# A change to a kernel

A Trainium2 kernel in raw Bass. Each change is traced through the code before it is run; then its result is given, and at the end why.

## The inputs

From the reference program:

~~~python
D_MODEL = 1024
BATCH = 1
SEQ = 256
DEPTH = 2
CHUNK = 64
Q_BLOCK = 128
HEAD_DIM = 64
N_HEADS_FOX = 6
N_HEADS_SB = 5
N_HEADS_DSA = 5
W_FOX = N_HEADS_FOX * HEAD_DIM
W_SB = N_HEADS_SB * HEAD_DIM
W_DSA = N_HEADS_DSA * HEAD_DIM
KV_LATENT = 128
N_IDX_HEADS = 4
IDX_DIM = 64
TOPK_MAX = 256
ROPE_THETA = 500000.0
ROPE_DIM = HEAD_DIM // 4
D_FF = 2816
N_BRANCH = 3
EPS = 1e-6
D_IN = 3 * W_FOX + N_HEADS_FOX + 3 * W_SB + W_DSA + KV_LATENT + N_IDX_HEADS * IDX_DIM + IDX_DIM + N_IDX_HEADS + N_BRANCH * D_MODEL
SWA_Q_HEADS = 8
SWA_KV_HEADS = 2
SWA_WINDOW = 128
MOBA_HEADS = 8
MOBA_BLOCK = 256
MOBA_TOPK = 3
MOBA_Q_CHUNK = 32
D_FF_2 = 4 * D_MODEL
ROPE_THETA_2 = 10000.0
NORM_EPS = 1e-6
NEG_INF = -1e30
SWA_Q_W = SWA_Q_HEADS * HEAD_DIM
SWA_KV_W = SWA_KV_HEADS * HEAD_DIM
MOBA_W = MOBA_HEADS * HEAD_DIM
IN_SPLITS = [SWA_Q_W, SWA_KV_W, SWA_KV_W, MOBA_W, MOBA_W, MOBA_W, D_MODEL, D_MODEL]
IN_W = int(sum(IN_SPLITS))
_drawn_inputs = setup_inputs
def setup_inputs(seed=0):
    out = dict(first_inputs(seed))
    for name, value in second_inputs(seed + 1).items():
        if name != "x":
            out[name + "_2"] = value
    return out
def setup_inputs(seed=0):
    import zlib
    import numpy as np
    out = dict(_drawn_inputs(seed))
    spreads = {}
    factors = {'g_kv_latent': 7.096,
     'g_idx_k': 3.031,
     'g_ffn2': 4.048,
     'g_final': 2.805,
     'rms_mix_2': 8.0,
     'q_norm_swa_2': 8.0,
     'k_norm_swa_2': 8.0,
     'q_norm_moba_2': 8.0,
     'k_norm_moba_2': 8.0,
     'swa_sinks_2': 8.0}
    for name, (base, spread) in spreads.items():
        noise = np.random.default_rng([zlib.crc32(name.encode()), seed]).standard_normal(out[name].shape)
        drawn = base * np.exp(spread * noise) if base else spread * noise
        out[name] = __import__('jax').numpy.asarray(drawn.astype(out[name].dtype))
    for name, factor in factors.items():
        out[name] = (out[name] * factor).astype(out[name].dtype)
    return out
~~~

## The kernel

This version passes the check below. Parts that the changes do not touch are left out, as marked.

~~~python
from contextlib import ExitStack
import numpy as np
import concourse.bass as bass
from concourse import mybir
ALU = mybir.AluOpType
ACT = mybir.ActivationFunctionType
AX = mybir.AxisListType
F32 = mybir.dt.float32
F32R = mybir.dt.float32r
I32 = mybir.dt.int32
P = 128
SEQ, D, LAYERS = 256, 1024, 2
# ... lines 13 to 22 left out
FF1 = 2816 // P
# ... lines 24 to 32 left out
TA, TB = 16, 8
# ... lines 34 to 40 left out
SLOTS1 = [(16, 8)] * FF1 + PROJ1 + GATE1 + UP1 + OUT + [(16, 8)] * FF1
# ... lines 42 to 60 left out
def parts_before(slots, kind, n):
    return sum(1 for s in slots[:n] if s[kind])
class LayerSems:
    def __init__(self, sem, parity):
# ... lines 65 to 67 left out
        self.hi_ready = [one("high_a_ready"), one("high_b_ready")]
# ... lines 69 to 121 left out
class Walk:
    def __init__(self, slots, n0, count, group, groups_before):
        self.tiles = [(n, kind, i, i == slots[n][kind] - 1)
                      for n in range(n0, n0 + count) for kind in (0, 1) for i in range(slots[n][kind])]
# ... lines 126 to 128 left out
        for e in range(group - 1, len(self.tiles), group):
            n, kind, _, end = self.tiles[e]
            if end:
                self.mark.append(("ab"[kind], parts_before(slots, kind, n + 1)))
# ... lines 133 to 136 left out
class Count:
    def __init__(self, eng, sem):
        self.eng, self.sem, self.n, self.loop = eng, sem, 0, None
    def value(self):
        return self.n if self.loop is None else self.loop + self.n
# ... lines 142 to 154 left out
    before = chain.n if chain else 0
# ... lines 156 to 167 left out
assert (FF1 - 7) // 2 == ADA_CHUNKS - 1
# ... lines 169 to 196 left out
def build(nc, a):
    with ExitStack() as ctx:
        start = 16512
        at = [start]
        def put(name, shape, dt=F32, where=None):
            size = int(np.prod(shape[1:])) * 4
            off = at[0] if where is None else where
            t = nc.alloc_sbuf_tensor_at(name, shape, dt, offset=off)
            if where is None:
                at[0] = off + (size + 31) // 32 * 32
            return t
        raw = [put(f"raw_{'ab'[k]}", [P, 2, (TA, TB)[k] * P]) for k in range(2)]
        whi = [put(f"weights_high_{'ab'[k]}", [P, 2, (TA, TB)[k] * P], F32R) for k in range(2)]
        wlo = [put(f"weights_low_{'ab'[k]}", [P, 2, (TA, TB)[k] * P], F32R) for k in range(2)]
# ... lines 211 to 297 left out
        lo_ready = [sem("low_a_ready"), sem("low_b_ready")]
# ... lines 299 to 311 left out
        def now():
            return sets[layer_at[0] % 2]
# ... lines 314 to 318 left out
        segments = {
            1: [("ffn_a", FF1), ("proj", 8), ("gate", 8), ("up", 3), ("out", 3), ("ffn_b", FF1)],
            2: [("proj", 6), ("gate", 6), ("up", 3), ("out", 3), ("ffn", FF2)],
        }
        SL = {1: SLOTS1, 2: SLOTS2}
        def landed_before(blk, kind, parity):
            return LAYERS * sum(1 for n, s in enumerate(SLOTS1) if s[kind] and n % 2 == parity) if blk == 2 else 0
        def per_layer(blk, kind, parity):
            return sum(1 for n, s in enumerate(SL[blk]) if s[kind] and n % 2 == parity)
        def lo_before(blk, kind):
            return LAYERS * parts_before(SLOTS1, kind, len(SLOTS1)) if blk == 2 else 0
        @block.sync
        def _(sp):
# ... lines 332 to 340 left out
            for blk in (1, 2):
                slots = SL[blk]
                for l in range(LAYERS):
                    n0 = 0
                    for name, count in segments[blk]:
                        def load(j, p, n0=n0, name=name):
                            static = isinstance(j, int)
                            for kind in (0, 1):
                                tiles = slots[n0 + j][kind] if static else slots[n0][kind]
                                if not tiles:
                                    continue
                                if not static:
                                    before = parts_before(slots, kind, n0) + j - 1
                                else:
                                    before = parts_before(slots, kind, n0 + j - 1) if n0 + j else -1
                                sp.wait_ge(lo_ready[kind], l * parts_before(slots, kind, len(slots))
                                           + before + (lo_before(blk, kind) + 2))
                                src = a[f"w{blk}_{name}_{'ab'[kind]}"]
                                sp.dma_start(raw[kind][:, p, 0:tiles * P],
# ... lines 360 to 365 left out
                            with sp.Fori(0, count // 2 - 1) as i:
                                for u in range(2):
                                    load(i * 2 + 2 + u, (n0 + u) % 2)
                        else:
                            for j in range(count):
                                load(j, (n0 + j) % 2)
                        n0 += count
            enter_layer(2 * LAYERS - 1)
            for t in range(NT):
                for h in range(2):
                    sp.wait_ge(now().x_ready, 9 + 2 * t + h)
                    sp.dma_start(a["out"][t * P:(t + 1) * P, h * 512:(h + 1) * 512],
                                 x[:, t, h * 512:(h + 1) * 512]).then_inc(out_done, 16)
            sp.wait_ge(out_done, 64)
        @block.gpsimd
        def _(pool):
            pool.sem_inc(lo_ready[0], 2)
            pool.sem_inc(lo_ready[1], 2)
            def ada_loads(l, f):
                for h in range(2):
                    if l and f == 0:
                        pool.wait_ge(last_layer_sems().ada_half[h], 2 * ADA_CHUNKS)
                    elif f:
                        pool.wait_ge(now().ada_half[h], ADA_CHUNKS)
                    pool.dma_start(ada_w[:, h, :, :], a["w2_ada"][l, f * ADA_CHUNKS, h]).then_inc(ada_in[h], 16)
                with pool.Fori(1, ADA_CHUNKS) as c:
                    for h in range(2):
                        pool.wait_ge(now().ada_half[h], c + f * ADA_CHUNKS)
                        pool.dma_start(ada_w[:, h, :, :],
                                       a["w2_ada"][l, c + f * ADA_CHUNKS, h]).then_inc(ada_in[h], 16)
            def load_parameters(k):
                blk, l = k // LAYERS + 1, k % LAYERS
                width = P1_END if blk == 1 else P2_END
                pool.dma_start(par[k % 2][:, 0:width], a[f"params{blk}"][l]).then_inc(params_in[k % 2], 16)
            def retire_last_layer(k, blk):
                if blk == 1:
                    pool.wait_ge(now().act_ready, 2)
                else:
                    pool.wait_ge(now().proj_copied, 8)
                pool.sem_clear(last_layer_sems().numbers)
                pool.sem_inc(layer_open, 1)
                if k + 1 < 2 * LAYERS:
                    load_parameters(k + 1)
            def turn_modulation(n):
                pool.wait_ge(ada_copied, n + 1)
                pool.dma_start(ada_rows_out[n].rearrange("(r c) -> r c", c=SEQ), ada_row[:, :]).then_inc(ada_stored, 16)
                pool.wait_ge(ada_stored, 16 * (n + 1))
                half = MOD // 2
# ... lines 414 to 419 stand in the diff
                enter_layer(k)
                blk, l = k // LAYERS + 1, k % LAYERS
                if blk == 1:
                    ada_loads(l, 0)
                if k:
# ... lines 425 to 431 stand in the diff
        def await_next_layer(eng, n0):
            if n0 and 0 < layer_at[0] < 2 * LAYERS - 1:
                eng.wait_ge(layer_open, layer_at[0])
        def turn_list(blk, order):
            return [[(i, source(blk, i), 64 if (blk, i) == (1, 6) else P) for i in pair] for pair in order]
        def source(blk, i):
            if blk == 1:
                if i < 2:
                    return lambda t: tok1[:, t, 3, P + i * P:P + (i + 1) * P]
                if i < 4:
                    return lambda t: dup1[:, t, i - 2, :]
                c = (i - 4) * P
                return lambda t: tok1[:, t, 2, c:min(c + P, DSA * HD)]
            if 4 <= i < 6:
                return lambda t: dup2[:, t, i - 4, :]
            c = i * P if i < 4 else 768 + (i - 6) * P
            return lambda t: tok2[:, t, c:c + P]
        TURNS = {1: turn_list(1, [(0, 1), (2, 3), (4, 5), (6,)]),
                 2: turn_list(2, [(0, 1), (4, 5), (2, 3), (6, 7), (10, 11), (8, 9), (12, 13)])}
        TURNED = {1: lambda i: (tt1[:, i, :], SCALE if i >= 4 else 1.0),
                  2: lambda i: (tt2[:, i, :], SCALE if i < 4 or 6 <= i < 10 else 1.0)}
        TOKENS = {1: {("ckv", 0): 2, ("turn", 0): 3, ("turn", 1): 5, ("turn", 2): 5, ("turn", 3): 5},
                  2: {("turn", h): 1 if h < 3 else 2 for h in range(7)}}
        PREP = ("ckv", "kv", "turn", "idx")
        G_AT = {1: Walk(SLOTS1, FF1 + 8, 8, KD, Walk(SLOTS1, FF1 + 4, 4, KD, 4).groups_after).groups_after,
                2: Walk(SLOTS2, 6, 6, KD, 6).groups_after}
        @block.tensor
        def _(pe):
            state = {}
            def mm3(out, l_hi, l_lo, r_hi, r_lo, start, stop):
                pe.matmul(out, l_hi, r_hi, start=start, stop=False, skip_group_check=True)
                pe.matmul(out, l_hi, r_lo, start=False, stop=False, skip_group_check=True)
                return pe.matmul(out, l_lo, r_hi, start=False, stop=stop, skip_group_check=True)
            def wait_part(l, blk, kind, n):
                slots = SL[blk]
                count = n if not isinstance(n, int) else parts_before(slots, kind, n + 1) - 1
                pe.wait_ge(lo_ready[kind], l * parts_before(slots, kind, len(slots))
                           + lo_before(blk, kind) + count + 3)
            def wait_ffn_part(l, blk, kind, n0, j):
                slots = SL[blk]
                pe.wait_ge(lo_ready[kind], l * parts_before(slots, kind, len(slots))
                           + lo_before(blk, kind) + parts_before(slots, kind, n0) + j + 3)
            def ada_rows(l, n0):
                sems = now()
                def sums():
                    pe.wait_ge(sems.ada_lo_ready, 1 if n0 == 0 else 2)
                    out = ps[0:ADA_ROWS, ADA_BANK, 0:SEQ]
# ... lines 479 to 512 left out
            def feed_forward(l, blk, n0, tiles, gates, extra={}):
                state.setdefault("gated", 0)
                g0 = state["gated"]
                def gate_up(j, p):
# ... lines 517 to 519 left out
                    for m in range(gates):
                        for k in range(KD):
# ... lines 522 to 527 left out
                            if isinstance(j, int) and j == tiles - 1:
                                last_mm = mm3(ps[:, bank, 0:SEQ], whi[0][:, p, c:c + P], wlo[0][:, p, c:c + P],
                                              hhi[:, k, :], hlo[:, k, :], k == 0, k == KD - 1)
                                continue
                            pe.matmul(ps[:, bank, :], whi[0][:, p, c:c + P],
                                      hboth[:, k, :, :].rearrange("p a b -> p (a b)"),
                                      start=k == 0, stop=False, skip_group_check=True)
                            last_mm = pe.matmul(ps[:, bank, SEQ:2 * SEQ], wlo[0][:, p, c:c + P], hhi[:, k, :],
                                                start=False, stop=k == KD - 1, skip_group_check=True)
                    last_mm.then_inc(now().used[0], 1)
                def down(j, p, first_tile, last_tile):
                    wait_ffn_part(l, blk, 1, n0, j)
                    pe.wait_ge(now().gated_ready, g0 + j + 1)
                    for t in range(NT):
                        for h in range(2):
                            last_mm = mm3(ps[:, 4 + 2 * t + h, :], ghi[:, p, t * P:(t + 1) * P],
                                          glo[:, p, t * P:(t + 1) * P],
                                          whi[1][:, p, h * 512:(h + 1) * 512], wlo[1][:, p, h * 512:(h + 1) * 512],
# ... lines 546 to 549 left out
                def step(j, p, turn):
# ... lines 551 to 553 left out
                    if turn is None and j in extra:
# ... lines 555 to 559 left out
            def enter(l, blk, tile):
                n, kind, i, end = tile
# ... lines 562 to 568 left out
            def weight(tile):
                n, kind, i, _ = tile
                return whi[kind][:, n % 2, i * P:(i + 1) * P], wlo[kind][:, n % 2, i * P:(i + 1) * P]
# ... lines 572 to 580 left out
            def project_turned(l, blk, walk, count, copied_before):
                for g in range(count):
                    bank = (g + copied_before) % ROW_BANKS
                    pe.wait_ge(now().proj_copied, g + copied_before + 1 - ROW_BANKS)
                    for k in range(KD):
# ... lines 586 to 592 left out
                        m = mm3(ps[:, bank, 0:SEQ], whi[kind][:, n % 2, c:c + P], wlo[kind][:, n % 2, c:c + P],
# ... lines 594 to 598 left out
            def project_rows(l, blk, n0, pairs, pairs_before):
                for pair in range(pairs_before, pairs_before + pairs):
                    for kind in (0, 1):
                        w = (512, 256)[kind]
                        for half in range(2):
                            n = n0 + 2 * (pair - pairs_before) + half
                            wait_part(l, blk, kind, n)
                            for t in range(NT):
# ... lines 607 to 611 left out
                                for i in range(KD // 2):
                                    k = half * (KD // 2) + i
                                    need_h(k)
                                    m = mm3(ps[:, g % ROW_BANKS, 0:w], hhi[:, k, t * P:(t + 1) * P],
                                            hlo[:, k, t * P:(t + 1) * P], whi[kind][:, n % 2, i * w:(i + 1) * w],
                                            wlo[kind][:, n % 2, i * w:(i + 1) * w], k == 0, k == KD - 1)
# ... lines 618 to 743 left out
            def ticks(l, blk, items, gates, walk):
# ... lines 745 to 747 left out
                for tick in range(len(items) + TURN_LAG + 1):
                    g = gate_of(blk, tick)
                    if g is not None:
# ... lines 751 to 757 left out
            def turn_y(blk, first, end):
                if first == 0:
                    pe.wait_ge(now().gate_copied, 24 if blk == 1 else 16)
                y = y1 if blk == 1 else y2
                for i in range(first, end):
# ... lines 763 to 769 left out
                    if i % 2 == 1 or i == end - 1:
                        m.then_inc(now().y_turned, 1)
            def up_and_out(l, blk, up_walk, tiles, branches, out_n0):
# ... lines 773 to 789 left out
                for n in range(out_n0, out_n0 + 3):
                    for kind in (0, 1):
                        rows = SL[blk][n][kind] // KD
                        if rows:
                            wait_part(l, blk, kind, n)
                        if not rows:
                            continue
# ... lines 797 to 802 left out
                        for r, t, h in order:
# ... lines 804 to 807 left out
                            m = mm3(ps[:, 4 + 2 * t + h, :], hhi[:, k, t * P:(t + 1) * P],
                                    hlo[:, k, t * P:(t + 1) * P], whi[kind][:, n % 2, c:c + 512],
                                    wlo[kind][:, n % 2, c:c + 512], k == 0, k == KD - 1)
# ... lines 811 to 820 left out
            for blk in (1, 2):
                for l in range(LAYERS):
                    enter_layer(LAYERS * (blk - 1) + l)
                    state.clear()
                    if blk == 1:
                        norm(ada, behind=0 if l else 14)
                        feed_forward(l, 1, 0, FF1, 2)
                        norm(ada_rows(l, 0))
                        pe.wait_ge(consts_in, 16)
                        project_rows(l, 1, FF1, 2, 0)
                        project_turned(l, 1, Walk(SLOTS1, FF1 + 4, 4, KD, 4), 12, 8)
                        pe.wait_ge(params_in[layer_at[0] % 2], 16 * (layer_at[0] // 2 + 1))
                        ticks(l, 1, schedule1(), 24, Walk(SLOTS1, FF1 + 8, 8, KD, 0))
                        turn_y(1, Y_EARLY, YT1)
                        up_and_out(l, 1, Walk(SLOTS1, FF1 + 16, 3, YT1, 0), YT1, 3, FF1 + 19)
                        norm(before=8)
                        feed_forward(l, 1, FF1 + 22, FF1, 2)
                        ada = ada_rows(l, FF1 + 22)
# ... lines 839 to 851 left out
        def _(act):
# ... lines 853 to 858 left out
            def split_high(l, blk, kind, n, p=None, j=None, n0=None):
                slots = SL[blk]
                if j is None:
                    if n >= len(slots) or not slots[n][kind]:
                        return
                    p, width = n % 2, slots[n][kind] * P
                    seq = sum(1 for i in range(n) if i % 2 == p and slots[i][kind])
                    reuse = parts_before(slots, kind, n - 1) if n >= 2 else 0
                else:
                    width = slots[n0][kind] * P
                    seq = sum(1 for i in range(n0) if i % 2 == 0 and slots[i][kind]) if p == 0 else \
                        sum(1 for i in range(n0) if i % 2 == 1 and slots[i][kind])
                    seq = seq + j[1]
                    reuse = parts_before(slots, kind, n0) + j[0] - 1
                if j is None and n < 2 and layer_at[0]:
                    last = SL[1 if layer_at[0] <= LAYERS else 2]
                    act.wait_ge(last_layer_sems().used[kind], parts_before(last, kind, len(last) - 1 + n))
# ... lines 876 to 879 left out
                act.activation(whi[kind][:, p, 0:width], raw[kind][:, p, 0:width], ACT.Copy).then_inc(now().hi_ready[kind], 1)
            def row_guesses(first=False):
                def square(t, h):
                    if not first:
# ... lines 884 to 886 left out
                for t in range(NT):
                    if first:
# ... lines 889 to 898 left out
            def norm(cols, shifts=None, between=None, after=None, first=False):
                before = KD * state.get("norms", 0)
                state["norms"] = state.get("norms", 0) + 1
                row_guesses(first)
                if between:
                    between()
                for k in range(KD):
# ... lines 906 to 908 left out
                    if shifts is None:
# ... lines 910 to 925 left out
            def rsqrt(width, scale):
                chain(act.activation(rs0[:, 0:width], ms[:, 0:width], ACT.Ln, scale=scale, bias=eps))
                act.activation(rs0[:, 0:width], rs0[:, 0:width], ACT.Exp, scale=-0.5).then_inc(now().guess_ready, 1)
            eps = small[:, 60:61]
            def feed_forward(l, blk, n0, tiles, gates, extra={}):
                e0 = tiles - 1 if blk == 1 and n0 else 0
                def step(j, p, i):
                    act.wait_ge(now().used[0], j + (n0 + 1))
                    if i is None and j == tiles - 2:
                        await_next_layer(act, n0)
                    closing = i is None and j == tiles - 1
# ... lines 937 to 955 left out
                    if i is None and j in extra:
                        extra[j]()
                    if blk == 1 and i is None and j == tiles - 3:
# ... lines 959 to 973 left out
            def project_turned(l, blk, n0, groups_before):
                w = Walk(SL[blk], n0, 4, KD, groups_before)
# ... lines 976 to 987 left out
            def project_rows(l, blk, n0, pairs, pairs_before, during={}):
                for pair in range(pairs_before, pairs_before + pairs):
# ... lines 990 to 992 left out
                    for kind in (0, 1):
                        w = (512, 256)[kind]
                        for t in range(NT):
                            g = 4 * pair + 2 * kind + t
                            if t == NT - 1:
                                mark = ("ab"[kind], parts_before(SL[blk], kind, n + 2))
# ... lines 999 to 1079 left out
            def ticks(l, blk, items, gates, walk, n0):
                for tick in range(len(items) + TURN_LAG + 1):
# ... lines 1082 to 1084 left out
                    if g is not None and g % 3 == 0:
# ... lines 1086 to 1088 left out
                    if g is not None:
# ... lines 1090 to 1100 left out
            def token_rsqrt(width):
                seen(now().ms_ready, "ms")
                rsqrt(width, 1.0)
# ... lines 1104 to 1151 left out
            for blk in (1, 2):
                for l in range(LAYERS):
# ... lines 1154 to 1156 left out
                    first = blk == 1 and l == 0
                    starts = dict(between=(lambda: split_high(l, blk, 0, 0)) if first else None,
                                  after=lambda: (split_high(l, blk, 0, 1) if first else None, split_high(l, blk, 1, 0)))
                    if blk == 1:
                        act.wait_ge(params_in[layer_at[0] % 2], 16 * (layer_at[0] // 2 + 1))
                        norm(lambda k: pr()[:, P1_G + k:P1_G + k + 1], first=l == 0, **starts)
                        feed_forward(l, 1, 0, FF1, 2)
                        norm(lambda k: pr()[:, P1_G + 8 + k:P1_G + 9 + k])
                        project_rows(l, 1, FF1, 2, 0)
                        done_groups = project_turned(l, 1, FF1 + 4, 4)
                        w = Walk(SLOTS1, FF1 + 8, 8, KD, done_groups)
                        ticks(l, 1, schedule1(), 24, w, FF1 + 8)
                        turn_y(1, YT1)
                        up_and_out(l, 1, FF1 + 16)
                        norm(lambda k: pr()[:, P1_G + 16 + k:P1_G + 17 + k], after=lambda: split_high(l, 1, 0, FF1 + 23))
                        feed_forward(l, 1, FF1 + 22, FF1, 2)
# ... lines 1173 to 1190 left out
        def _(dve):
# ... lines 1192 to 1197 left out
            def split_low(l, blk, kind, n, p=None, j=None, n0=None):
                slots = SL[blk]
                if j is None:
                    if n >= len(slots) or not slots[n][kind]:
                        return
                    p, width, count = n % 2, slots[n][kind] * P, parts_before(slots, kind, n + 1)
                else:
                    width, count = slots[n0][kind] * P, j + (parts_before(slots, kind, n0) + 1)
                dve.wait_ge(now().hi_ready[kind], count)
                dve.tensor_tensor(wlo[kind][:, p, 0:width], raw[kind][:, p, 0:width],
                                  whi[kind][:, p, 0:width].bitcast(F32), ALU.subtract).then_inc(lo_ready[kind], 1)
            def newton(width, scale):
                seen(now().guess_ready, "guess")
                w = slice(0, width)
# ... lines 1212 to 1233 left out
            def norm(cols=None, between=None, after=None):
# ... lines 1235 to 1240 left out
                if cols:
                    for k in range(KD):
                        seen(now().hhi_ready, "hhi")
                        src = ps[:, NORM_BANK + k % 4, (k // 4) * SEQ:(k // 4 + 1) * SEQ]
                        dve.scalar_tensor_tensor(hlo[:, k, :], src, cols(k), hhi[:, k, :].bitcast(F32), ALU.mult,
                                                 ALU.subtract).then_inc(now().hlo_ready, 1)
                else:
                    for k in range(0, KD, 2):
# ... lines 1249 to 1251 left out
                        dve.tensor_tensor(hlo[:, k:k + 2, :], both, hhi[:, k:k + 2, :].bitcast(F32),
                                          ALU.subtract).then_inc(now().hlo_ready, 2)
# ... lines 1254 to 1261 left out
            def feed_forward(l, blk, n0, tiles, gates, extra={}):
# ... lines 1263 to 1266 left out
                def step(j, p, turn):
                    gated = fa if gates == 2 or p == 0 else fq
                    closing = turn is None and j == tiles - 1
                    if gates == 2:
                        c = f * ADA_CHUNKS + (0 if turn is None else turn + 1)
                        with_ada = turn is not None or j in (1, 2)
# ... lines 1273 to 1277 left out
                        def ada_part(k):
                            if not with_ada:
                                return
                            acc = ada_acc[:, 0:ADA] if turn is None else ada_acc[:, bass.ds((turn + 1) * ADA, ADA)]
# ... lines 1282 to 1318 left out
                        dve.tensor_tensor(glo[:, p, :], gated[:, :], ghi[:, p, :].bitcast(F32),
                                          ALU.subtract).then_inc(now().gated_ready, 1)
                        if turn is None and j == tiles - 2:
                            dve.wait_ge(now().ada_hi_ready, f + 1)
                            dve.tensor_tensor(ada_lo[:, :], ada_acc[:, :], ada_hi[:, :].bitcast(F32),
                                              ALU.subtract).then_inc(now().ada_lo_ready, 1)
                    elif closing:
# ... lines 1326 to 1328 left out
                        dve.tensor_tensor(glo[:, p, :], gated[:, :], ghi[:, p, :].bitcast(F32),
                                          ALU.subtract).then_inc(now().gated_ready, 1)
                    else:
# ... lines 1332 to 1336 left out
                        dve.tensor_tensor(glo[:, p, :], gated[:, :], ghi[:, p, :].bitcast(F32),
                                          ALU.subtract).then_inc(now().gated_ready, 1)
                    if turn is None and n0 + j < FF1 - 1 or turn is None and n0:
                        split_low(l, blk, 0, n0 + j + 2)
                        split_low(l, blk, 1, n0 + j + 1)
                    elif turn is None:
                        pass
                    else:
                        split_low(l, blk, 0, None, p, j + 2, n0)
                        split_low(l, blk, 1, None, 1 - p, j + 1, n0)
                    if turn is None and j in extra:
                        extra[j]()
                    if n0 and turn is None and j == tiles - 2:
                        await_next_layer(dve, n0)
                        next_layer(split_low, 0, 0)
                        if layer_at[0] >= LAYERS - 1:
                            next_layer(modulation_columns)
                    if gates == 1 and closing:
                        next_layer(split_low, 0, 1)
# ... lines 1356 to 1359 left out
                for t in range(NT):
                    for h in range(2):
                        sum_complete(t, h, now().used[1], parts_before(SL[blk], 1, n0 + tiles))
# ... lines 1363 to 1390 left out
            def row_splits(l, blk, n0, pair):
                n = n0 + 2 * pair
                split_low(l, blk, 1, n + 1)
                split_low(l, blk, 0, n + 2)
                split_low(l, blk, 0, n + 3)
                split_low(l, blk, 1, n + 2)
            def projections1(l):
                row_splits(l, 1, FF1, 0)
                row_splits(l, 1, FF1, 1)
                for n, work in enumerate((tokens1, tokens1_forget, tokens1_index, tokens1_queries), FF1 + 4):
                    split_low(l, 1, 1, n + 1)
                    split_low(l, 1, 0, n + 2)
# ... lines 1403 to 1411 left out
            def item_early(blk, items, tick):
# ... lines 1413 to 1440 left out
                elif kind == "ckv":
                    dve.wait_ge(now().prep_copied, 1)
                    for r in (slice(32, 64), slice(96, P)):
                        dve.tensor_tensor(frow[r, :], ps[r, bank, SEQ:2 * SEQ], frow[r, :].bitcast(F32),
                                          ALU.subtract).then_inc(now().forget_rows_ready, 1)
                elif kind == "idx":
                    dve.wait_ge(now().prep_copied, count_upto(items, tick, lambda k: k in PREP))
                    for t, c in ((0, slice(0, P)), (1, slice(P, 3 * P))):
                        base = consts[:, C_CHUNK + c.start:C_CHUNK + c.stop] if h == 0 else iscore[:, c]
                        m = dve.scalar_tensor_tensor(iscore[:, c], s[:, c], tok1[:, t, 1, 320 + h:321 + h], base,
                                                     ALU.mult, ALU.add)
                        if t == 0:
                            chain.also(m)
                    m.then_inc(now().index_added, 1)
                    dve.wait_ge(now().index_added, h + 1)
                    dve.wait_ge(now().dve_chain, chain.value())
            def item_late(items, tick):
                if tick < 0 or tick >= len(items) or not items[tick] or items[tick][0] != "sb":
                    return
                s = sm[:, tick % SLOTS, :]
                u = aux[:, tick % 2, :]
                dve.wait_ge(now().log_ready, count_upto(items, tick, lambda k: k == "sb"))
                chain(dve.scalar_tensor_tensor(u, s, 0.0, u, ALU.max, ALU.add))
                chain.also(dve.tensor_tensor_scan(run[:, 0:P][:, ::-1], u[:, 0:P][:, ::-1], u[:, 0:P][:, ::-1], 0.0,
                                                  ALU.add, ALU.bypass))
                chain(dve.tensor_tensor_scan(run[:, P:3 * P][:, ::-1], u[:, P:3 * P][:, ::-1], u[:, P:3 * P][:, ::-1],
                                             0.0, ALU.add, ALU.bypass))
                dve.tensor_tensor(s, s, run[:, :], ALU.subtract).then_inc(now().stick_ready, 1)
            def item_y(blk, items, tick):
                if tick < 0 or tick >= len(items) or not items[tick] or items[tick][0] not in HEADS:
                    return
                kind, h = items[tick]
                e = count_upto(items, tick, lambda k: k in HEADS)
                dve.wait_ge(now().pv_ready, e)
                y = y1 if blk == 1 else y2
                c = {"fox": 0, "sb": 384, "dsa": 768, "swa": 0, "moba": 512}[kind] + h * HD
                src = ps[:, 6 + e % 2, 0:P].rearrange("p (t d) -> p t d", t=NT)
                out = y[:, :, c:c + HD]
                if kind == "sb":
                    dve.tensor_copy(out, src).then_inc(now().y_done, 1)
                    return
                r = rowsum[:, tick, :]
                if kind == "swa":
                    chain(dve.tensor_tensor(r, r, sinkexp[:, tick, :], ALU.add))
                chain(dve.reciprocal(r, r))
                dve.tensor_tensor(out, src, r.unsqueeze(2).broadcast_to([P, NT, HD]), ALU.mult).then_inc(now().y_done, 1)
            def ticks(l, blk, items, gates, n0):
                for tick in range(len(items) + TURN_LAG + 2):
                    g, before = gate_of(blk, tick), gate_of(blk, tick - 1)
                    item_late(items, tick - 1)
                    if tick < len(items) and items[tick]:
                        item_early(blk, items, tick)
# ... lines 1493 to 1500 stand in the diff
                        TOKEN_WORK[blk][tick]()
            def rotate(x1, x2, cos, sin, tmp):
                chain.also(dve.tensor_tensor(tmp[0], x1, cos, ALU.mult))
                chain.also(dve.tensor_tensor(tmp[1], x2, sin, ALU.mult))
                chain.also(dve.tensor_tensor(tmp[2], x2, cos, ALU.mult))
                chain(dve.tensor_tensor(tmp[3], x1, sin, ALU.mult))
                chain.also(dve.tensor_tensor(x1, tmp[0], tmp[1], ALU.subtract))
                chain(dve.tensor_tensor(x2, tmp[2], tmp[3], ALU.add))
            def rotate1(v, heads):
                h = v.rearrange("p t (h d) -> p t h d", d=HD)
                r = consts[:, C_ROPE:C_ROPE + 32].rearrange("p (t c d) -> p t c d", t=NT, c=2)
                shape = [P, NT, heads, ROPE1]
                cos = r[:, :, 0, :].unsqueeze(2).broadcast_to(shape)
                sin = r[:, :, 1, :].unsqueeze(2).broadcast_to(shape)
                rotate(h[:, :, :, 0:ROPE1], h[:, :, :, ROPE1:2 * ROPE1], cos, sin,
                       [rope_tmp[:, i, :, 0:heads, :] for i in range(4)])
            def tokens1():
                dve.wait_ge(now().proj_copied, 8)
                for t in range(NT):
                    lat, key = tok1[:, t, 3, 0:P], tok1[:, t, 2, DSA * HD:DSA * HD + HD]
                    chain(dve.tensor_tensor(iscore[:, 0:P], lat, lat, ALU.mult))
                    chain(dve.tensor_reduce(ms[:, t:t + 1], iscore[:, 0:P], AX.X, ALU.add))
                    chain(dve.tensor_tensor(iscore[:, P:P + HD], key, key, ALU.mult))
                    chain(dve.tensor_reduce(ms[:, 2 + t:3 + t], iscore[:, P:P + HD], AX.X, ALU.add))
                chain(dve.tensor_scalar(ms[:, 0:2], ms[:, 0:2], 1.0 / P, None, ALU.mult))
                dve.tensor_scalar(ms[:, 2:4], ms[:, 2:4], 1.0 / HD, None, ALU.mult).then_inc(now().ms_ready, 1)
                bias = pr()[:, P1_BF:P1_BF + FOX].unsqueeze(1).broadcast_to([P, NT, FOX])
                chain(dve.tensor_tensor(fsp[:, 0, :, :], tok1[:, :, 1, 324:324 + FOX], bias, ALU.add))
                dve.scalar_tensor_tensor(fsp[:, 1, :, :], fsp[:, 0, :, :], -1.0, fsp[:, 0, :, :], ALU.mult,
                                         ALU.max).then_inc(now().tok_ask, 1)
            def tokens1_forget():
                newton(4, 1.0)
                chain.also(dve.tensor_scalar(tok1[:, 0, 3, 0:P], tok1[:, 0, 3, 0:P], rstd[:, 0:1], None, ALU.mult))
                dve.tensor_scalar(tok1[:, 1, 3, 0:P], tok1[:, 1, 3, 0:P], rstd[:, 1:2], None,
                                  ALU.mult).then_inc(now().tokens_ready, 1)
                dve.wait_ge(now().tok_answer, 1)
                chain(dve.tensor_scalar(fsp[:, 2, :, :], fsp[:, 0, :, :], 0.0, None, ALU.min))
                chain(dve.tensor_tensor(fsp[:, 1, :, :], fsp[:, 1, :, :], fsp[:, 2, :, :], ALU.subtract))
                chain.also(dve.memset(fcol[:, :, :, :], 0.0))
                chain(dve.tensor_reduce(folded_id[:, :], ident.rearrange("p (a b) -> p b a", b=32), AX.X, ALU.add))
                chain.also(dve.tensor_copy(pick[:, :, :], folded_id[:, 0:FOX].unsqueeze(2).broadcast_to([P, FOX, P])))
                dve.tensor_copy(fcol[:, :, :, 0:FOX],
                                fsp[:, 1, :, :].unsqueeze(2).broadcast_to([P, NT, 4, FOX])).then_inc(now().tokens_ready, 1)
            def tokens1_index():
                for t in range(NT):
                    key = tok1[:, t, 2, DSA * HD:DSA * HD + HD]
                    chain(dve.scalar_tensor_tensor(key, key, rstd[:, 2 + t:3 + t], pr()[:, P1_GIDX:P1_GIDX + HD],
                                                   ALU.mult, ALU.mult))
# ... lines 1549 to 1580 left out
                chain(dve.tensor_tensor(v, v, r, ALU.mult))
                h0 = 0
                for g, n in groups:
                    gain = pr()[:, P2_QK + g * HD:P2_QK + (g + 1) * HD].unsqueeze(1).broadcast_to([P, n, HD])
                    chain.also(dve.tensor_tensor(v[:, h0:h0 + n, :], v[:, h0:h0 + n, :], gain, ALU.mult))
                    h0 += n
                dve.wait_ge(now().dve_chain, chain.value())
            def tokens2_turn(c0, heads, t):
                v = tok2[:, t, c0:c0 + heads * HD].rearrange("p (h d) -> p h d", d=HD)
                shape = [P, heads, ROPE2]
                cos = rope2[:, t, 0, :].unsqueeze(1).broadcast_to(shape)
                sin = rope2[:, t, 1, :].unsqueeze(1).broadcast_to(shape)
                rotate(v[:, :, 0:ROPE2], v[:, :, ROPE2:HD], cos, sin,
                       [rope_tmp2[:, i, 0:heads * ROPE2].rearrange("p (h d) -> p h d", d=ROPE2) for i in range(4)])
            def tokens2_a_rotate():
                newton(NT * 10, 1.0)
                for t in range(NT):
                    tokens2_scale(0, 10, [(0, SWA), (1, 2)], t)
                    tokens2_turn(0, 10, t)
                for g in range(2):
                    key = tok2[:, :, 512 + g * HD:512 + (g + 1) * HD]
                    chain.also(dve.tensor_copy(dup2[:, :, g, 0:HD], key))
                    chain.also(dve.tensor_copy(dup2[:, :, g, HD:2 * HD], key))
                dve.drain().then_inc(now().tokens_ready, 1)
            def tokens2_b(t, turn):
                if t == 0 and not turn:
                    newton(NT * 16, 1.0)
                if turn:
                    tokens2_turn(768, 16, t)
                else:
                    tokens2_scale(768, 16, [(2, MOBA), (3, MOBA)], t)
                if turn and t == NT - 1:
                    dve.drain().then_inc(now().tokens_ready, 1)
            TOKEN_WORK = {
                1: {3: tokens1_latent,
                    12: lambda: top_rounds(0, 2), 13: lambda: top_rounds(0, 2), 14: lambda: top_rounds(0, 2),
                    15: lambda: top_rounds(0, 2), 16: lambda: top_rounds(1, 2), 17: lambda: top_rounds(1, 2),
                    18: lambda: top_rounds(1, 2), 19: lambda: (top_rounds(1, 2), finish_selection())},
                2: {1: lambda: tokens2_b(0, False), 3: lambda: tokens2_b(0, True),
                    5: lambda: tokens2_b(1, False), 7: lambda: tokens2_b(1, True)}}
            def turn_y(first, tiles):
                for i in range(first, tiles, 2):
                    w = min(2, tiles - i)
                    seen(now().yhi_ready, "yhi")
                    dve.scalar_tensor_tensor(ylo[:, i:i + w, :].rearrange("p a b -> p (a b)"),
                                             ps[:, (i // 2) % 4, 0:w * SEQ], 0.5,
                                             yhi[:, i:i + w, :].bitcast(F32).rearrange("p a b -> p (a b)"),
                                             ALU.mult, ALU.subtract).then_inc(now().ylo_ready, 1)
# ... lines 1629 to 1634 stand in the diff
                        split_low(l, blk, *splits.pop(0))
                def merged_low(f):
                    dve.wait_ge(now().merged_high, f + 1)
                    dve.tensor_tensor(hlo[:, f, :], msum[:, f % 2, :], hhi[:, f, :].bitcast(F32),
                                      ALU.subtract).then_inc(now().merged_ready, 1)
                for f in range(KD):
                    last_slot = walk.tiles[(f + 1) * walk.group - 1][0]
                    split_until(last_slot - 1)
                    sem_, val = walk.mark[f]
                    dve.wait_ge({"a": now().used[0], "b": now().used[1], "g": now().group_done}[sem_], val)
                    dve.wait_ge(now().gates_ready, f + 1)
                    bank = UP_BANKS[f % 4]
                    if f:
                        dve.wait_ge(now().merged_sum, f)
                    if f > 1:
                        dve.wait_ge(now().merged_ready, f - 1)
                    dve.scalar_tensor_tensor(
                        mt[:, 0:branches, :].rearrange("p a b -> p (a b)"),
                        g[:, f * branches:(f + 1) * branches, :].rearrange("p a b -> p (a b)"), 1.0,
                        ps[:, bank:bank + 2, :].rearrange("p a b -> p (a b)")[:, 0:branches * SEQ],
                        ALU.add, ALU.mult).then_inc(now().up_taken, 1)
                    if f:
                        merged_low(f - 1)
                    dve.wait_ge(now().up_taken, f + 1)
                    if branches == 3:
                        chain(dve.tensor_tensor(mt[:, 0, :], mt[:, 0, :], mt[:, 1, :], ALU.add))
                    dve.tensor_tensor(msum[:, f % 2, :], mt[:, 0, :], mt[:, branches - 1, :],
                                      ALU.add).then_inc(now().merged_sum, 1)
                    if f == KD - 1:
                        merged_low(f)
                    if splits[0][1] <= last_slot + 1:
                        split_low(l, blk, *splits.pop(0))
                while splits:
                    split_low(l, blk, *splits.pop(0))
                if gt:
                    seen(now().gain_copied, "gain", 2)
                for t in range(NT):
                    for h in range(2):
                        sum_complete(t, h, now().used[0], parts_before(SL[blk], 0, n0 + 6))
                        c = slice(h * 512, (h + 1) * 512)
                        if gt:
                            gained_residual(t, h, now().x_ready)
                        else:
                            dve.tensor_tensor(x[:, t, c], ps[:, 4 + 2 * t + h, :], x[:, t, c],
                                              ALU.add).then_inc(now().x_ready, 1)
            def modulation_columns(l, blk):
                dve.wait_ge(params_in[layer_at[0] % 2], 16 * (layer_at[0] // 2 + 1))
                dve.wait_ge(mod_in, 32 * (l + 1))
# ... lines 1683 to 1713 left out
            own(dve.tensor_scalar(k_, k_, 12582912.0, None, ALU.subtract))
            for part in TWO_PI:
                own(dve.tensor_scalar(tmp, k_, part, None, ALU.mult))
                own(dve.tensor_tensor(rope2[:, :, :, :], rope2[:, :, :, :], tmp, ALU.subtract))
# ... lines 1718 to 1721 left out
            for blk in (1, 2):
                for l in range(LAYERS):
# ... lines 1724 to 1726 left out
                    def first_splits(ada=pending_ada):
                        if blk == 1:
                            split_low(l, blk, 0, 1)
                        if ada:
                            keep_ada(*ada)
                        split_low(l, blk, 1, 0)
                    pending_ada = None
                    if blk == 1:
                        g = lambda k: pr()[:, P1_G + k:P1_G + k + 1]
                        norm(g, between=None if l else (lambda: split_low(l, blk, 0, 0)), after=first_splits)
                        feed_forward(l, 1, 0, FF1, 2)
                        norm(lambda k: g(8 + k), after=lambda: (keep_ada(l, 0, now()), split_low(l, 1, 1, FF1),
                                                                       split_low(l, 1, 0, FF1 + 1)))
# ... lines 1740 to 1743 left out
                        ticks(l, 1, schedule1(), 24, FF1 + 8)
                        turn_y(Y_EARLY, YT1)
                        merge(l, 1, Walk(SLOTS1, FF1 + 16, 3, YT1, G_AT[1]), FF1 + 16, 3, False)
                        norm(lambda k: g(16 + k), after=lambda: split_low(l, 1, 0, FF1 + 23))
                        feed_forward(l, 1, FF1 + 22, FF1, 2)
                        pending_ada = (l, 1, now())
                    else:
                        if l == 0:
                            dve.wait_ge(tables_ready, 1)
                            final_norm()
                            split_low(l, blk, 0, 1)
# ... lines 1755 to 1760 left out
                        norm(after=lambda: split_low(l, 2, 0, 19))
                        feed_forward(l, 2, 18, FF2, 1, {0: lambda: gain_diagonals(40, 0),
                                                        1: lambda: gain_diagonals(40, 1)})
def lay_out(inputs):
# ... lines 1765 to 1782 left out
    for name, gu, down in (("w1_ffn_a", "w_ffn1_gu", "w_ffn1_down"), ("w1_ffn_b", "w_ffn2_gu", "w_ffn2_down")):
        t = as_tiles(inputs[gu])
        both = np.concatenate([t[:, :FF1], t[:, FF1:]], axis=2)
        a[name + "_a"] = both.transpose(0, 1, 3, 2, 4).reshape(LAYERS, FF1, P, 16 * P)
        a[name + "_b"] = inputs[down].reshape(LAYERS, FF1, P, D)
# ... lines 1788 to 1790 left out
    w, at, cut = inputs["w_in"], 0, {}
    for key, n in (("qa", 384), ("ka", 384), ("va", 384), ("fa", FOX), ("qb", 320), ("kb", 320), ("vb", 320),
                   ("qc", 320), ("ckv", 128), ("qi", 256), ("ki", 64), ("wi", IDX), ("gates", 3 * D)):
        cut[key] = w[:, :, at:at + n]
        at += n
    groups = [("qc", "ki"), ("ckv", "qi"), ("va",), ("vb", "wi", "fa"), ("qa",), ("ka",), ("qb",), ("kb",)]
    slots = [pad(np.concatenate([cut[k] for k in g], axis=2), cols=384) for g in groups]
# ... lines 1798 to 1805 left out
    in_rows = row_parts(np.concatenate(slots[:4], axis=2))
    in_turned = turned_parts(np.concatenate(slots[4:], axis=2))
# ... lines 1808 to 1878 left out
~~~

## The check

Each version is built for the chip and then run in the instruction-level simulator with its race detector on. The run must end, and the outputs must be finite and agree with the reference within bounds. A version can fail by a data race, a semaphore race, a deadlock, NaN or inf, wrong values, a read of memory that it has not written, or a refusal by the build. The simulator fills memory that was never written with NaN and refuses most reads of bytes that still belong to an earlier tile.

## Change 1, to the kernel above

~~~diff
--- before.py
+++ after.py
@@ -414,6 +414,18 @@
                 with nc.allow_non_contiguous_dma(reason="rows to columns"):
                     pool.dma_start(mod_raw[:, n * half:(n + 1) * half],
                                    ada_rows_out[n].rearrange("(c p) -> p c", p=P)).then_inc(mod_in, 16)
+            def low_b_ready(l, blk, n):
+                slots = SL[blk]
+                return l * parts_before(slots, 1, len(slots)) + lo_before(blk, 1) + parts_before(slots, 1, n + 1) + 2
+            def split_low_b(l, blk, first, end):
+                for n in range(first, end):
+                    p, width = n % 2, SL[blk][n][1] * P
+                    if not width:
+                        continue
+                    pool.wait_ge(lo_ready[1], low_b_ready(l, blk, n - 1))
+                    pool.wait_ge(now().hi_ready[1], parts_before(SL[blk], 1, n + 1))
+                    pool.tensor_tensor(wlo[1][:, p, 0:width], raw[1][:, p, 0:width],
+                                       whi[1][:, p, 0:width].bitcast(F32), ALU.subtract).then_inc(lo_ready[1], 1)
             load_parameters(0)
             load_parameters(1)
             for k in range(2 * LAYERS):
@@ -425,7 +437,10 @@
                     retire_last_layer(k, blk)
                     if k <= LAYERS:
                         turn_modulation(2 * k - 1)
+                if blk == 2:
+                    split_low_b(l, 2, 7, 13)
                 if blk == 1:
+                    split_low_b(l, 1, FF1 + 9, FF1 + 17)
                     pool.wait_ge(now().scale_ready, 2 * NT + 1)
                     ada_loads(l, 1)
                     turn_modulation(2 * l)
@@ -1493,8 +1508,6 @@
                     if tick == len(items) + TURN_LAG + 1:
                         turn_y(0, Y_EARLY)
                     item_y(blk, items, tick - TURN_LAG - 2)
-                    if g is not None and g % 3 == 0:
-                        split_low(l, blk, 1, n0 + g // 3 + 1)
                     if before is not None and before % 3 == 1 and before < gates - 2:
                         split_low(l, blk, 0, n0 + before // 3 + 2)
                     if tick in TOKEN_WORK[blk]:
@@ -1629,6 +1642,8 @@
             def merge(l, blk, walk, n0, branches, gt):
                 g = g1 if blk == 1 else g2
                 split_low(l, blk, 0, n0 + 1)
+                dve.wait_ge(lo_ready[1], l * parts_before(SL[blk], 1, len(SL[blk])) + lo_before(blk, 1)
+                            + parts_before(SL[blk], 1, n0 + 1) + 2)
                 splits = [(k, n0 + i + d) for i in range(6) for k, d in ((1, 1), (0, 2))][:-1]
                 def split_until(slot):
                     while splits and splits[0][1] <= slot + 1:
~~~

### Trace

1. The diff by hunks. Hunk one adds `low_b_ready` and `split_low_b` on the Pool queue: it reads `raw[1]` and `whi[1]`, writes `wlo[1]`, waits on `lo_ready[1]` and `now().hi_ready[1]`, and increments `lo_ready[1]`. Hunk two calls it for block 2 slots 7 to 12 and block 1 slots FF1+9 to FF1+16. Hunk three removes the kind 1 `split_low` from the DVE `ticks`. Hunk four adds a DVE wait on `lo_ready[1]` in `merge`.

2. Do the removed and added slots match? Block 1 has `gates` 24 and n0 = FF1+8 = 30. The removed line ran at g = 0, 3, ..., 21 and gave slots 30+0+1 = 31 up to 30+7+1 = 38. The Pool range is `range(31, 39)`, that is 31 to 38. Block 2 has two branches of 8 groups, hence 16 gates (`gate_copied` 16), n0 = 6, and g = 0, 3, ..., 15, giving slots 7 to 12. The Pool range is `range(7, 13)`. A slot with no kind 1 part returned from `split_low` and is skipped by `if not width`. The sets are equal.

3. Who splits the slot before the first Pool slot? In block 1, `projections1` runs n = FF1+4 to FF1+7 with `split_low(l, 1, 1, n + 1)`, so the DVE reaches kind 1 of slot FF1+8 = 30. For slot 31 the Pool waits for `low_b_ready(l, 1, 30)` = l·parts + parts_before(31) + 2. The 2 is the pair given by `pool.sem_inc(lo_ready[1], 2)`. With every kind 1 part of slots 0 to 30 split once, that value is reached exactly. In block 2 the `row_splits` form with n = 4 ends with slot n+2 = 6, the slot wanted before 7. The block 2 caller is left out, but the removed line began at slot 7, so slot 6 had to be covered earlier.

4. Count by hand, layer 0 of block 1. If all slots before 39 carry kind 1, as the FFN slots (16, 8) do, the semaphore stands at 2+31 = 33 before slot 31. The Pool waits 33, then raises it to 34. PE's `wait_part` for slot 31 asks for parts_before(32) - 1 + 3 = 34: met by that increment alone. A middle trip, slot 35: Pool waits 37, raises to 38, and PE asks 38. Last, slot 38: Pool waits 40, raises to 41, and `merge` asks parts_before(39)+2 = 41. Any absent part shifts every side equally, since all use `parts_before`.

5. Two engines now increment one semaphore. Can different increments meet the same wait? The first Pool increment follows a wait for the last DVE increment. Each further Pool increment follows a wait for its predecessor. The DVE's next kind 1 split is in `splits`, whose first entry is `(1, n0 + 1)`, slot 39, issued after the new `merge` wait for 41. Within `ticks` only kind 0 is split by the DVE, which moves `lo_ready[0]`. `turn_y` holds no split. The order is therefore total, and the next layer starts again with the DVE after its own later splits.

6. Overwrites. Does the Pool write `wlo[1][:, p]` while PE still reads slot n-2 from it? The Pool waits `hi_ready[1] >= parts_before(n + 1)`, which ACT's write of `whi[1]` for slot n supplies. ACT's `split_high` computes `reuse = parts_before(slots, kind, n - 1)`, the count through slot n-2. The line that waits with it is left out, but ACT overwrites `whi` itself, which has the same PE reader and the same parity, so that wait also covers `wlo`. In the other direction, ACT may not overwrite `whi[1]` under the Pool's read, because PE waits for the Pool's increment before using the slot and ACT waits for PE's use.

7. Does the DMA reload `raw[1]` too early? SP waits for `before + (lo_before + 2)` with `before = parts_before(slots, kind, n0 + j - 1)`, the splits through slot n-2. For slot 33 that is 2+32 = 34, the Pool's increment for slot 31. The increment is attached to the `tensor_tensor`, and the Trainium skill's GPSIMD Engine Reference says a Pool instruction completes only when all eight cores are done and the writes have landed. That closes the reload and PE's read.

8. Consecutive Pool instructions are not a barrier between cores, by the same page. Each split keeps its partitions, so core k reads and writes its own 16. `raw` comes from a DMA; its landing is proved through ACT's read of it before `hi_ready`. Nothing crosses cores.

9. Can the Pool arrive too late, or be stuck? Block 1, k = 0: `ada_loads(l, 0)` waits at most `ada_half >= ADA_CHUNKS - 1`, produced during the first FFN. k = 1: `retire_last_layer` waits `act_ready` 2, and `turn_modulation(1)` waits `ada_copied` 2, supplied by `keep_ada` in `first_splits` at the layer's start. All of this precedes slot 31. Block 2, k = 2: `proj_copied` 8 comes from the first two of three row pairs, slots 0 to 3, before gate slot 7 is needed. `turn_modulation(3)` needs the fourth `keep_ada`, pending from the last layer of block 1 and due at this layer's start; its exact place is in a left-out part. k = 3 waits only for `proj_copied`.

10. Does the new work delay something that its own waits need? After the block 1 splits comes `scale_ready, 2 * NT + 1` = 5, a value that by its form belongs to the third norm, after `merge`. Slot 38 is the first up slot, whose ACT split was already required by the DVE inside `ticks`. So the Pool leaves the loop before the third norm. `ada_loads(l, 1)` and `turn_modulation(2 * l)` keep their places after that wait. `layer_open` is raised in `retire_last_layer`, before the splits. No cycle appears.

11. The per-layer set: `hi_ready` of layer k is cleared by the Pool in layer k+1, after its own waits in program order. Set k%2 had been cleared by the Pool in layer k-1's retirement. The new waiter cannot see an old count.

12. Operand legality. All three operands lie in SBUF, 128 partitions, at most 8·128 = 1024 columns, fp32 inputs and an F32R output, as on the DVE. GPSIMD may not touch PSUM, and none is touched. It does elementwise `tensor_tensor`. The Trainium skill does not say whether its F32R output differs; a subtraction in fp32 is expected. Two-input DVE work only blocks on the shared port; that costs time.

13. Orders lost with the removed block. The DVE no longer waits for `hi_ready[1]` in `ticks`, and PE no longer learns DVE progress from kind 1 splits. Visible DVE items have their own waits: `pv_ready`, `log_ready`, `prep_copied`, `index_added`. `merge` waits `used`, `gates_ready` and `merged_high`. PE's and ACT's tick bodies are left out, so a buffer reuse that leaned on the removed order cannot be excluded, but no printed line shows one.

14. Weighing. The counts meet, the increments form one chain, and the Pool's position shows no cycle. The riskiest new access is the Pool's write of `wlo[1]` against PE's read of slot n-2, closed by `pool.wait_ge(now().hi_ready[1], parts_before(SL[blk], 1, n + 1))`. The remaining doubt is a race from an unseen implied order. The forecast is a pass.

Verdict before the run: it passes the check (chance of passing: 76 in 100).

### Result

The version passed the check. It also gave the right result on a Trainium2 chip.

## Why change 1 passed

A near version deadlocked:

~~~text
DeadlockException: Deadlock detected!
simulate(): machine quiescent with 41 timeline(s) still parked — deadlock:
  core 0 I-12219: parked on SemWait { wait: SyncWait { sync_type: semaphore, id: 167, ant_name: Some("merged_sum_0"), wait_mode: sem_ge_imm, wait_value: Some(1), wait_reg: None }, receive_overhead_ns: 8 }
  core 0 I-15689: parked on SemWait { wait: SyncWait { sync_type: semaphore, id: 105, ant_name: Some("low_b_ready"), wait_mode: sem_ge_imm, wait_value: Some(144), wait_reg: None }, receive_overhead_ns: 11 }
[cut]
~~~

From that version to this one:

~~~diff
--- before.py
+++ after.py
@@ -439,5 +439,5 @@
                         turn_modulation(2 * k - 1)
                 if blk == 2:
-                    split_low_b(l, 2, 7, 12)
+                    split_low_b(l, 2, 7, 13)
                 if blk == 1:
                     split_low_b(l, 1, FF1 + 9, FF1 + 17)
~~~

The easiest place to break is the handover of the kind 1 splits between the DVE and the Pool, since both engines raise `lo_ready[1]` and every slot must be split exactly once. The removed DVE line covered slots 7 to 12 in block 2 (g = 0 to 15 in threes, n0 = 6). `split_low_b(l, 2, 7, 13)` covers the same six. The line `pool.wait_ge(lo_ready[1], low_b_ready(l, blk, n - 1))` starts the Pool only after the previous split. The new wait in `merge` makes the DVE resume at slot 13 only after slot 12.

The near version called `split_low_b(l, 2, 7, 12)`, so nobody split slot 12, the first up slot (6 + 6). `low_b_ready` stays one short. The wait for 144 is likely the new one in `merge`, PE's `wait_part` for slot 12, or SP's before it loads slot 14 (if that slot has a kind 1 part), which ask for the same value. The message does not name the engine, and `SLOTS2` is left out, so 144 cannot be recomputed. The waiter on `merged_sum_0` >= 1 is likely ACT, starved because the DVE never reaches its first merge sum; suffix 0 fits block 2, layer 0. The rule, one increment per awaited split, comes from the code.

The trace in hindsight. The forecast was right. Step 2 decided it by matching the removed slots, 31 to 38 and 7 to 12, with the Pool's ranges; steps 4 and 5 tied them to the waits: Pool 33 then 34 for slot 31, 40 then 41 for slot 38, and 41 in `merge`. Step 6 rested on ACT's left-out reuse wait, step 9 on the unseen place of the fourth `keep_ada`, step 10 on a guess about `scale_ready`, step 12 on an expectation about F32R output, and step 13 on unseen tick bodies. The simulator pass settles these doubts for its checks, races included. The correct chip result supports the Pool subtraction and the absence of a hang there, but does not prove that no race is possible.

To carry over. When splits that feed a counting semaphore move to another engine, list the removed and added slots end by end, including the exclusive bound of `range`. Then check that the taker waits for the last increment of the giver, and the giver for the last of the taker, before either goes on.
